# A change to a kernel

A Trainium2 kernel in raw Bass. Each change is traced through the code before it is run; then its result is given, and at the end why.

## The inputs

From the reference program:

~~~python
D_MODEL = 1024
BATCH = 1
SEQ = 256
DEPTH = 1
RWKV_HEADS = 8
RWKV_HD = 64
RWKV_W = RWKV_HEADS * RWKV_HD
DECAY_LORA = 64
ICLR_LORA = 64
VRES_LORA = 32
GATE_LORA = 128
LNX_EPS = 64e-5
SB_HEADS = 8
SB_HD = 64
SB_W = SB_HEADS * SB_HD
SB_BLOCK = 128
MEM_LEN = 256
MEM_HEADS = 4
MEM_HD = 128
MEM_W = MEM_HEADS * MEM_HD
N_BRANCH = 3
BRANCH_W = 512
D_FF = 2816
CONV_W = 3
NORM_EPS = 1e-6
RWKV_SPLITS = (RWKV_W, RWKV_W, RWKV_W, DECAY_LORA, ICLR_LORA, GATE_LORA)
RWKV_COLS = sum(RWKV_SPLITS)
IN_COLS = RWKV_COLS + 3 * SB_W + MEM_W + N_BRANCH * D_MODEL
DEPTH_2 = 2
N_A = DEPTH_2 // 2
N_B = DEPTH_2 - N_A
M_HEADS = 4
M_DQK = 128
M_DV = D_MODEL // M_HEADS
M_CHUNK = 64
M_SPLITS = [M_HEADS * M_DQK, 2 * M_HEADS * M_DQK, 2 * M_HEADS * M_DQK + M_HEADS * M_DV,
            2 * M_HEADS * M_DQK + 2 * M_HEADS * M_DV, 2 * M_HEADS * M_DQK + 2 * M_HEADS * M_DV + M_HEADS]
M_IN = 2 * M_HEADS * M_DQK + 2 * M_HEADS * M_DV + 2 * M_HEADS
A_HEADS = 8
MOBA_TOPK = 3
def setup_inputs(seed=0):
    out = dict(first_inputs(seed))
    for name, value in second_inputs(seed + 1).items():
        if name != "x":
            out[name + "_2"] = value
    return out
def setup_inputs(seed=0):
    import zlib
    import numpy as np
    out = dict(_drawn_inputs(seed))
    spreads = {}
    factors = {'decay_w2': 6.812,
     'iclr_a0': 4.123,
     'k_k': 4.18,
     'k_a': 2.86,
     'lnx_g': 3.355,
     'lnx_b': 8.0,
     'sb_q_norm_g': 6.12,
     'sb_k_norm_g': 5.764,
     'mem_norm_g': 8.0,
     'mem_q_norm_g': 8.0,
     'mem_k_norm_g': 8.0,
     'conv_b': 3.658,
     'a_h_norm_2': 5.182,
     'kv_norm_2': 8.0,
     'k_norm_2': 8.0,
     'b_norm_2': 8.0,
     'b_q_norm_2': 8.0,
     'f_conv_b_2': 6.134}
    for name, (base, spread) in spreads.items():
        noise = np.random.default_rng([zlib.crc32(name.encode()), seed]).standard_normal(out[name].shape)
        drawn = base * np.exp(spread * noise) if base else spread * noise
        out[name] = __import__('jax').numpy.asarray(drawn.astype(out[name].dtype))
    for name, factor in factors.items():
        out[name] = (out[name] * factor).astype(out[name].dtype)
    return out
~~~

## The kernel

This version passes the check below. Parts that the changes do not touch are left out, as marked.

~~~python
from contextlib import ExitStack
import concourse.bass as bass
from concourse import mybir
import numpy as np
F32 = mybir.dt.float32
F32R = mybir.dt.float32r
ALU = mybir.AluOpType
ACT = mybir.ActivationFunctionType
AX = mybir.AxisListType
P = 128
T = 256
TT = T // P
# ... lines 13 to 17 left out
CH = 64
# ... lines 19 to 36 left out
CONSTS = [("ones", P), ("eps", 2), ("ident", P), ("bones", P), ("mask4", 4 * P), ("lev", 6 * CH), ("idc", CH), ("rev", P),
# ... lines 38 to 47 left out
def constants():
    c = np.zeros((P, NCON), np.float32)
    def put(name, a):
        at, k = CCOL[name]
        c[:a.shape[0], at:at + k] = a
    i = np.arange(P)
    s, t = i[:, None], i[None, :]
    same = (s // CH) == (t // CH)
    put("ident", np.eye(P))
# ... lines 57 to 60 left out
    lev = []
    for m in (1, 2, 4, 8, 16, 32):
        off = (s // (2 * m) == t // (2 * m)) & ((s // m) % 2 == 1) & ((t // m) % 2 == 0)
        level = np.eye(P) - off
        lev.append(np.concatenate([level[:CH, :CH], level[CH:, CH:]], 0))
    put("lev", np.concatenate(lev, 1))
    put("idc", (s % CH == np.arange(CH)[None, :]) * 1.0)
# ... lines 68 to 72 left out
    half = 16
# ... lines 74 to 76 left out
    cos[:half] = cos[half:2 * half] = np.cos(ang)
    sin[:half] = sin[half:2 * half] = np.sin(ang)
# ... lines 79 to 81 left out
    for m in range(half):
        rot[m + half, m] = -1.0
        rot[m, m + half] = 1.0
    put("rot", rot)
    put("scan", np.tile((np.arange(T) % CH != 0) * 1.0, (P, 1)))
# ... lines 87 to 96 left out
assert ORDER[2] == 0
LIN = ([f"rw{u}" for u in range(7)] + ["sq0", "sq1", "sk0", "sk1", "sv0", "sv1", "mq0", "mq1",
       "mk0", "mk1", "mv0", "mv1"] + [f"br{m}.{n}" for m, n in BR]
       + [f"wo{u}" for u in range(4)] + ffn_units(0)
       + ["lq0", "lq1", "lk0", "lk1", "lv00", "lv01", "lv10", "lv11", "lo0", "lo1", "lo2", "lo3"]
       + [f"aw{u}" for u in range(4)] + ffn_units(1)
       + [f"bq{u}" for u in range(4)] + [f"bk{u}" for u in range(4)] + ["bv00", "bv01", "bv10", "bv11"]
       + [f"as{h}" for h in range(8)] + [f"bo{u}" for u in range(4)] + ffn_units(2))
def slot_ends():
    ends, blocks = {}, 0
    for i, n in enumerate(LIN):
        if n.startswith("as"):
            continue
        token = n in ("sv0", "sv1", "mv0", "mv1") or n[:2] in ("lv", "bv")
        blocks += 12 if n.startswith("br") else KF if n.startswith("down") else 2 * KD
        ends[n] = -(-blocks // SLOT)
        if token and n[-1] == "1":
            ends[LIN[i - 1]] = ends[n]
    return ends
SLOT_END = slot_ends()
B0 = SLOT_END["mv1"]
B1 = B0 + KD * 3 * 12 // SLOT
SM = (["rx", "rm", "dl0", "al0", "dl1", "al1", "gl0", "gl1", "kn0", "kn1",
       "sqn0", "sqn1", "skn0", "skn1"] + [f"z{h}" for h in range(8)] + ["bon0", "bon1"]
      + [f"cs{h}" for h in range(8)] + ["mqn0", "mqn1", "mkn0", "mkn1", "so0", "so1", "ms0", "ms1", "so2", "so3"])
# ... lines 122 to 131 stand in the diff
SM += ["y0", "y1"] + ["mean0", "mean1", "var0", "var1"]
SM += ["r2", "r3", "gt", "gcol"]
SM += ["mb0", "sc0", "mb1", "sc1", "dn0", "nm0", "mb2", "sc2", "dn1", "nm1", "hn0", "mb3", "sc3",
       "dn2", "nm2", "hn1", "dn3", "nm3", "hn2", "hn3", "r4", "r5"]
SM += [f"b{_n}{u}" for _n in ("qr", "qn", "kr", "kn") for u in range(4)]
for _h in range(9):
    SM += ([f"at{_h}"] if _h < 8 else []) + ([f"ao{_h - 1}"] if _h else [])
SM += ["r6"]
def program(nc, ins, out):
    ctx = ExitStack()
    with ctx:
        sems = {}
        def sem(name):
# ... lines 145 to 158 stand in the diff
        def free(name):
            r, i = unit[name]
            return sem(f"free{r}{i % 4}")
        def freed(name):
            return free(name), unit[name][1] // 4 + 1
        KB = 256
        ARENA = 206
        MID = 104.5
        arena = ctx.enter_context(nc.sbuf_tensor("arena", [P, int(MID * KB)], F32))
        arena2 = ctx.enter_context(nc.sbuf_tensor("arena2", [P, int((ARENA - MID) * KB)], F32))
        start = nc.sbuf_base - int(ARENA * KB) * 4
        places = [(4 * i, 4 * i + 4) for i in range(RING + HRING)] + [
            (62.5, 78.5), (78.5, 104.5), (104.5, 160.5), (160.5, 206)]
        rounded = [nc.alloc_sbuf_tensor_at(f"rounded{i}", [P, int((b - a) * KB)], F32R,
                                           offset=start + int(a * 1024)) for i, (a, b) in enumerate(places)]
        def view(kb, c, n, off=0):
            at = int(kb * KB) + off
            half = int(MID * KB)
            assert at >= half or at + c * n <= half
            v = arena[:, at:at + c * n] if at < half else arena2[:, at - half:at - half + c * n]
# ... lines 179 to 181 left out
        con1 = view(48, 1, NCON1)
        par = view(57.75, 1, NPAR)
        assert NCON1 <= 9.75 * KB and NPAR <= 2.75 * KB
# ... lines 185 to 193 left out
        T2 = view(base + 12, 2, 512)
# ... lines 195 to 203 left out
        LT = view(r0 + 28, 16, CH)
# ... lines 205 to 228 left out
        sqm = [view(r0 + at, 2, T) for at in (8, 10, 28, 30)]
# ... lines 230 to 232 left out
        X = view(base, 2, 512)
        XC = view(z1 + 40.5, 2, 512)
        XT = view(z1 + 32, 16, P)
# ... lines 236 to 256 left out
        assert z1 + 45.5 <= ARENA
# ... lines 258 to 285 left out
        def cst(name, rows=P):
            at, k = CCOL[name]
            if at >= NCON1:
                return con2[0:rows, at - NCON1:at - NCON1 + k]
            return con1[0:rows, at:at + k]
        def pcol(name, i=0, rows=P):
            return par[0:rows, PCOL[name] + i:PCOL[name] + i + 1]
        ident, ones, bones = cst("ident"), cst("ones"), cst("bones")
        eps6, epsln = con1[:, CCOL["eps"][0]:CCOL["eps"][0] + 1], con1[:, CCOL["eps"][0] + 1:CCOL["eps"][0] + 2]
        omm = small[:, 0:14]
        PRE = SLOT_END["mv1"] + 3
        H_AT = ((), (0,), (1,), (2, 3), (4, 5), (6, 7), ())
        UPS = KF
        def fr(ap):
            first = ap.tensor.name == arena.name
            row = int(MID * KB) if first else int((ARENA - MID) * KB)
            part_, at = ap.offset // row, ap.offset % row + (0 if first else int(MID * KB))
            for (a, b), place in zip(places, rounded):
                if a * KB <= at < b * KB:
                    w = int((b - a) * KB)
                    return bass.AP(tensor=place, offset=part_ * w + at - int(a * KB),
                                   ap=[[w, ap.ap[0][1]]] + [list(x) for x in ap.ap[1:]])
            raise AssertionError(at / KB)
        def both(x, k):
            a, b = fr(x[0][:, k, :]), fr(x[1][:, k, :])
            assert a.tensor.name == b.tensor.name
# ... lines 312 to 317 left out
        def bc(ap, n):
            return ap.unsqueeze(1).to_broadcast([ap.shape[0], n, ap.shape[1]])
        def ready(eng, name, n=1):
            eng.wait_ge(sem(name), n)
        def up_loop(eng, body, first, last=None):
# ... lines 323 to 330 left out
        block = ctx.enter_context(nc.Block())
        @block.sync
        def _(sp):
            nslots = ins["w"].shape[0]
            assert nslots % RING == 0
            def slot(i, j):
                sp.dma_start(ring[j], ins["w"][bass.ds(i * RING + j, 1), :, :]
                             .rearrange("a p n -> p (a n)")).then_inc(sem(f"w{j}"), 16)
            slot(0, 0)
# ... lines 340 to 342 left out
            for j in range(1, RING):
                slot(0, j)
            def branch_slot(s):
                at = []
                for q in (2 * (s - B0), 2 * (s - B0) + 1):
                    m, n = BR[q // 3]
                    h = 3 * (3 * m + ORDER.index(n)) + q % 3
                    at.append((B0 + h // 2) * P * SLOT * P + h % 2 * 512)
                assert at[1] > at[0]
                sp.dma_start(ring[s % RING].rearrange("p (a n) -> p a n", a=2),
                             bass.AP(tensor=ins["w"].tensor, offset=at[0],
                                     ap=[[SLOT * P, P], [at[1] - at[0], 2], [1, 512]]))\
                    .then_inc(sem(f"w{s % RING}"), 16)
            i1 = -(-B1 // RING)
            for s in range(RING, i1 * RING):
                sp.wait_ge(sem("slots_used"), s - RING + 1)
                if B0 <= s < B1:
                    branch_slot(s)
                else:
                    slot(s // RING, s % RING)
            with sp.Fori(i1, nslots // RING) as i:
                for j in range(RING):
                    sp.wait_ge(sem("slots_used"), i * RING + (j - RING + 1))
                    slot(i, j)
            ready(sp, "x_final", KD)
            sp.dma_start(out, xT).then_inc(sem("stored"), 16)
# ... lines 369 to 375 stand in the diff
                    ins_.then_inc(sem("slots_used"), 1)
                    state["inc"] = False
                return ins_
            def weights(n):
                s, b = state["slot"], state["blk"]
                if b == 0:
                    pe.wait_ge(sem("w_rest"), s + 1)
                    state["inc"] = s > 0
                state["blk"] = b + n
                if state["blk"] == SLOT:
                    state["slot"], state["blk"] = s + 1, 0
                c = slice(b * P, (b + n) * P)
                return fr(upper[s % HRING][:, c]), fr(ring[s % RING][:, c])
            def mm3(o, w, x, start, stop, turn=False, shared=False):
                for n, (a, b) in enumerate(((0, 0), (1, 0), (0, 1))):
                    l, m = (x[b], w[a]) if turn else (w[a], x[b])
                    last = mm(o, l, m, start and n == 0, stop and n == 2, shared)
                return last
            def part(x, *at):
                return fr(x[0][at]), fr(x[1][at])
            def open_(name):
                r, i = unit[name]
                assert state[r] == i, (name, i, state[r])
# ... lines 399 to 405 stand in the diff
                for n, name in enumerate(names):
                    o = open_(name)
                    for m in range(2):
                        for k in range(nk):
                            w = weights(1)
                            if wait and n == 0 and m == 0:
                                pe.wait_ge(sem(wait), k + 1)
                            last = mm3(o[:, m * T:(m + 1) * T], w, part(src, slice(0, P), k), k == 0, k == nk - 1)
                    close(last, name)
            def mm_sum(o, w, x, k, start, stop):
                mm(o[:, :], w[0], both(x, k), start, False)
                return mm(o[:, 0:T], w[1], fr(x[0][:, k, :]), False, stop)
            def project_sum(names, src, nk=KD, ready_k=None):
                for n, name in enumerate(names):
                    o = open_(name)
                    for k in range(nk):
                        w = weights(1)
                        if ready_k and n == 0:
                            ready_k(k)
                        last = mm_sum(o, w, src, k, k == 0, k == nk - 1)
                    close(last, name)
            def project_first(name, src, wait, per=1):
                o = open_(name)
                assert state["blk"] == 0
                w = [[], []]
                for m in range(2):
                    w[m] = [weights(1) for k in range(KD)]
                    if m:
                        state["inc"] = False
# ... lines 435 to 439 left out
                for m in range(2):
                    for k in range(6, KD):
                        if m == 0:
                            ready(pe, wait, k // per + 1)
                        elif k == 6:
                            state["inc"] = True
# ... lines 446 to 448 left out
            def project_tok(names, src, wait=None, ks=range(KD)):
                o = [bank(n) if ks[0] else open_(n) for n in names]
# ... lines 451 to 465 left out
            def reduce_pairs(names, lhs, src, s, n0=0):
                for u, name in enumerate(names):
# ... lines 468 to 508 left out
            def mem_tok(ks):
                o = [bank(n) for n in ("mv0", "mv1")]
# ... lines 511 to 518 left out
            def sb_scores(c):
# ... lines 520 to 522 left out
                for n, b in enumerate((0, 64)):
                    mm(o[n][:, 0:T], sbqk[b:b + 64, 4 + c, 0:P], sbqk[b:b + 64, c, :], True, True)
                for n, b in enumerate((0, 64)):
# ... lines 526 to 548 left out
            project_mem("mk0", True)
# ... lines 550 to 552 left out
            project_mem("mk1", False)
            for h in range(4, 8):
                sb_sums(h)
            open_("mv0")
            open_("mv1")
            mem_tok(range(2))
            for u, name in enumerate(("mqn0", "mqn1", "mkn0", "mkn1")):
# ... lines 560 to 573 left out
            def mem_turn(h):
                o = open_(f"mt{h}")
                ready(pe, "mem_p", h + 1)
                for m in range(2):
                    for t in range(TT):
                        last = nc.tensor.transpose(o[:, (2 * m + t) * P:(2 * m + t + 1) * P],
                                                   mP[:, h % 2, t * T + m * P:t * T + (m + 1) * P], ident)
# ... lines 581 to 588 left out
            def turned(t, n):
# ... lines 590 to 592 left out
                for c in range(4):
                    last = nc.tensor.transpose(o[:, c * P:(c + 1) * P], src[:, c, t * P:(t + 1) * P], ident)
# ... lines 595 to 615 left out
            mem_values(3)
            turned(0, "v")
            turned(0, "b")
            ARv = AR.rearrange("p (a c) n -> p a c n", a=2)
            for i in range(0, 16, 2):
                t, c = i // 8, i % 8 // 2
                o = [open_(f"qd{i}"), open_(f"qd{i + 1}")]
                ts = slice(t * P, (t + 1) * P)
                for n, b in enumerate((0, 64)):
                    mm(o[n][:, 0:T], K1[b:b + 64, c, ts], ARv[b:b + 64, :, c, ts], True, True)
                for n, b in enumerate((0, 64)):
                    close(mm(o[n][:, T:2 * T], LC[b:b + 64, c, ts], ARv[b:b + 64, :, c, ts], True, True),
                          f"qd{i + n}")
            for t in range(TT):
                o = open_(f"mm{t}")
                pe.wait_ge(*freed(f"tr{t}.v"))
                for h in range(8):
                    if h % 4 == 0:
                        pe.wait_ge(*freed(f"qd{t * 8 + h + 3}"))
                    last = mm(o[:, h * 64:(h + 1) * 64], quadA[:, t * 8 + h, P:2 * P],
# ... lines 636 to 673 stand in the diff
                o = open_(f"ut{t}")
                pe.wait_ge(*freed(f"l5t{t}"))
                pe.wait_ge(*freed(f"tr{t}.a"))
                for h in range(8):
                    b = 64 * (h % 2)
                    last = mm(o[b:b + 64, h // 2 * P:(h // 2 + 1) * P], tok[:, t * 4 + 3, h * 64:(h + 1) * 64],
                              XTt(t * 8 + h), True, True)
                close(last, f"ut{t}")
                o = open_(f"zz{t}")
                pe.wait_ge(*freed(f"mm{t}"))
                for h in range(8):
                    last = mm(o[:, h * 64:(h + 1) * 64], XTt(t * 8 + h), MM[:, t, h * 64:(h + 1) * 64],
                              True, True)
                close(last, f"zz{t}")
            def branch(u):
                m, n = BR[u]
                o = open_(f"br{m}.{n}")
                for k in range(KD):
                    mm3(o[:, 0:T], weights(1), part(H, slice(0, P), k), k == 0, k == KD - 1)
                if u in (0, 2 * KD):
# ... lines 694 to 698 left out
            for q in range(4):
                t, hs = q // 2, slice(CH * (q % 2), CH * (q % 2) + CH)
                if q:
                    o = open_(f"sa{q}")
                    pe.wait_ge(*freed(f"ut{t}"))
                    ready(pe, "state", q)
# ... lines 705 to 723 left out
            for c in range(4):
                o = open_(f"y{c // 2}") if c % 2 == 0 else o
                for t in range(TT):
# ... lines 727 to 731 left out
                    for q in range(max(2 * t, 1), 2 * t + 2):
                        for b in (0, 64):
                            last = mm(o[b:b + 64, to + q % 2 * CH:to + q % 2 * CH + CH], ST[q][:, c, b:b + 64],
                                      AR[:, 4 + c, q * CH:(q + 1) * CH], False, q == 2 * t + 1)
# ... lines 736 to 748 left out
            def ffn(f, rms):
                a0, s0 = unit[f"up{f}.0"][1], state["slot"]
                assert state["blk"] == 0 and state["A"] == a0
                def up(i, j):
                    ai = a0 + j
                    pe.wait_ge(sem(f"freeA{ai % 4}"), i + ai // 4)
                    for m in range(2):
                        s = s0 + 2 * j + m
                        pe.wait_ge(sem("w_rest"), i * 8 + (s + 1))
                        state["inc"] = True
                        for k in range(KD):
                            c = slice(k * P, (k + 1) * P)
                            last = mm3(psA[ai % 4][:, m * T:(m + 1) * T],
# ... lines 762 to 771 left out
                state["slot"], state["A"] = s0 + 2 * UPS, a0 + UPS
# ... lines 773 to 790 left out
            for t in range(TT):
                last = mm(o[:, t * 4:t * 4 + 4], rowG[0:4, t * P:(t + 1) * P], ident[0:4, 0:4], True, True)
# ... lines 793 to 823 left out
            def gate_half(u, m):
                name = f"lo{u}"
                o = open_(name) if m == 0 else bank(name)
# ... lines 827 to 871 left out
            def scores(h):
# ... lines 873 to 875 left out
                mm(o[:, 0:P], ident, cst("negC")[:, 0:P], False, True)
                mm(o[:, P:3 * P], aq[:, h, P:T], ak[:, h, :], True, False)
                close(mm(o[:, 2 * P:3 * P], ident, cst("negC")[:, 2 * P:3 * P], False, True), f"as{h}")
# ... lines 879 to 882 left out
            def turn(h):
                o = open_(f"at{h}")
                ready(pe, "a_p", h + 1)
                for b, s in enumerate((0, 1, 2)):
                    last = nc.tensor.transpose(o[:, b * P:(b + 1) * P], aP[:, h % 3, s * P:(s + 1) * P], ident)
                close(last, f"at{h}")
            def values(h):
                o = open_(f"ao{h}")
                pe.wait_ge(*freed(f"at{h}"))
# ... lines 892 to 907 left out
            assert state["A"] == len(LIN) and state["B"] == len(SM)
            assert state["slot"] == ins["w"].shape[0] and state["blk"] == 0
        @block.scalar
        def _(act):
# ... lines 912 to 916 left out
            def split_one(s, use):
                act.wait_ge(sem(f"w{s % RING}"), use * 16)
                A(fr(upper[s % HRING]), ring[s % RING], ACT.Copy).then_inc(sem("w_upper"), 1)
# ... lines 920 to 927 left out
            def take(name):
                if name in SLOT_END:
                    split_to(SLOT_END[name] + 2)
                act.wait_ge(*full(name))
                return bank(name)
            def upper_of(tag, src, dst, n=KD, w=1, k0=0):
                for k in range(k0, n):
                    ready(act, f"{tag}_f", k + 1)
                    A(fr(dst[:, k * w:(k + 1) * w, :]), src[:, k * w:(k + 1) * w, :], ACT.Copy)\
                        .then_inc(sem(f"{tag}_upper"), 1)
            def release(ins_, name):
                ins_.then_inc(free(name), 1)
            def A(o, i, f, **kw):
                return nc.scalar.activation(o, i, f, **kw)
# ... lines 942 to 945 left out
            def gained(tag, g, units, x):
                per = KD // len(units)
                for u, name in enumerate(units):
                    split_to(SLOT_END[name] + 2)
                    ready(act, x, u + 1)
                    for k in range(per * u, per * u + per):
                        A(fr(GX[tag][0][:, k, :]), xT[:, k, :], ACT.Copy, scale=pcol(g, k))\
# ... lines 953 to 955 left out
            def inverse_root(names, dst, n, s, slots=0):
                for u, name in enumerate(names):
                    release(A(dst[:, 2 * u:2 * u + 2, :], take(name)[:, :], ACT.Ln, bias=eps6,
                              scale=1.0 / n), name)
                split_to(slots)
                for u, name in enumerate(names):
                    act.wait_ge(*freed(name))
                    c = dst[:, 2 * u:2 * u + 2, :]
                    A(c, c, ACT.Exp, scale=-0.5).then_inc(sem(s), 1)
            act.dma_start(con1[:, 0:NCON0], ins["con"][:, 0:NCON0]).then_inc(sem("ld_con"), 16)
# ... lines 966 to 969 left out
            for k in range(KD):
                act.wait_ge(sem(f"ld_x{k // 4}"), 16)
                A(fr(xgH[:, k, :]), xT[:, k, :], ACT.Copy, scale=pcol("n1", k)).then_inc(sem("xg_upper"), 1)
# ... lines 973 to 983 left out
            def shift_own(u):
                act.wait_ge(*freed(f"rw{u}"))
                for m in range(2):
                    c = 2 * u + m
                    A(pb[:, c, :], raw[:, u % 2, m * T:(m + 1) * T], ACT.Copy, scale=omm[:, c:c + 1])\
                        .then_inc(sem("shift1"), 1)
            for u in range(7):
                split_to(min(SLOT_END[f"rw{u}"] + 4, 16))
                shift_own(u)
                for k in H_AT[u]:
                    ready(act, "h_x_f", k + 1)
                    A(fr(HH[:, k, :]), HL[:, k, :], ACT.Copy).then_inc(sem("h_x_upper"), 1)
                if u == 3:
                    act.dma_start(con1[:, NCON0:NCON1], ins["con"][:, NCON0:NCON1]).then_inc(sem("ld_con1"), 16)
# ... lines 998 to 1000 left out
            def copy2(name, dst):
                release(A(dst, take(name)[:, :], ACT.Copy), name)
# ... lines 1003 to 1005 left out
            copy2("sq0", sbqk[:, 0:2, :])
            copy2("sq1", sbqk[:, 2:4, :])
            split_to(21)
            for name, dst, b in (("dl", SG, "w0"), ("al", AA, "a0")):
                for u in range(2):
                    o = take(f"{name}{u}")
                    for m in range(2):
                        c = 2 * u + m
                        last = A(dst[:, c, :], o[:, m * T:(m + 1) * T], ACT.Sigmoid, bias=pcol(b, c))
                        if m == 0:
                            last.then_inc(sem("act_aux"), 1)
                    release(last, f"{name}{u}")
            copy2("gl0", GT[:, 0:2, :])
            copy2("gl1", GT[:, 2:4, :])
# ... lines 1020 to 1022 left out
            copy2("sk0", sbqk[:, 4:6, :])
# ... lines 1024 to 1029 left out
            copy2("sk1", sbqk[:, 6:8, :])
            for k in range(KD):
                ready(act, "h_m_f", k + 1)
                A(fr(memH[:, k:k + 1, :]), memT(k), ACT.Copy).then_inc(sem("h_m_upper"), 1)
            copy2("sv0", sbv[:, 0, :])
            copy2("sv1", sbv[:, 1, :])
            inverse_root(("sqn0", "sqn1", "skn0", "skn1"), sqs, 64, "sb_inv", SLOT_END["sv1"] + 3)
            copy2("mq0", mqk[:, 0:2, :])
            copy2("mq1", mqk[:, 2:4, :])
# ... lines 1039 to 1051 left out
            def sb_out(c):
                release(A(ys[:, 4 + c, :], take(f"so{c}")[:, 0:T], ACT.Copy), f"so{c}")
            soft_log(0)
            soft_log(1)
            copy2("mk0", mqk[:, 4:6, :])
            sb_exp(0)
            copy2("mk1", mqk[:, 6:8, :])
            split_to(SLOT_END["mv1"])
            sb_exp(1)
            for u, name in enumerate(("mqn0", "mqn1", "mkn0", "mkn1")):
# ... lines 1062 to 1065 left out
            for u, name in enumerate(("mqn0", "mqn1", "mkn0", "mkn1")):
                act.wait_ge(*freed(name))
                A(sqm[u], sqm[u], ACT.Exp, scale=-0.5).then_inc(sem("mem_inv"), 1)
            def mem_exp(h):
                ready(act, "mem_max", h + 1)
                o = take(f"ms{h}")
                for t in range(TT):
# ... lines 1073 to 1075 left out
                    if t == 0:
                        last.then_inc(sem("act_aux"), 1)
                release(last, f"ms{h}")
            def mem_out(h):
                release(A(ys[:, 8 + h, :], take(f"mo{h}")[:, 0:T], ACT.Copy), f"mo{h}")
            def token_copy(t, n):
                release(A(tok[:, 4 * t + "vbka".index(n), :], take(f"tr{t}.{n}")[:, :], ACT.Copy,
# ... lines 1083 to 1085 left out
            copy2("mv0", mv[:, 0, :])
            copy2("mv1", mv[:, 1, :])
            sb_out(2)
            sb_out(3)
            copy2("mt0", mPT[:, 0, :])
            mem_exp(2)
            token_copy(1, "b")
            copy2("mt1", mPT[:, 1, :])
            mem_out(0)
            mem_exp(3)
            token_copy(1, "a")
            copy2("mt2", mPT[:, 0, :])
            mem_out(1)
            token_copy(0, "a")
            copy2("mt3", mPT[:, 1, :])
            mem_out(2)
            mem_out(3)
            token_copy(0, "b")
            split_to(PRE)
            for t in range(TT):
# ... lines 1106 to 1121 stand in the diff
                name = "br%d.%d" % BR[u]
                if u >= 2:
                    act.wait_ge(*freed("br%d.%d" % BR[u - 2]))
                A(sgm[:, u % 2, :], take(name)[:, 0:T], ACT.Sigmoid).then_inc(sem("gate"), 1)
            def merged_upper(m):
                ready(act, "merged", m + 1)
                A(fr(mgH[:, m, :]), mg[:, m, :], ACT.Copy).then_inc(sem("merged_upper"), 1)
            for u in range(3):
                gate_of(u)
            for u in range(2):
                copy2(f"y{u}", YT[:, 2 * u:2 * u + 2, :])
            gate_of(3)
            gate_of(4)
            for u in range(2):
                release(A(YQ[:, 2 * u:2 * u + 2, :], take(f"var{u}")[:, :], ACT.Ln, bias=epsln,
                          scale=1.0 / 64), f"var{u}")
            act.wait_ge(*freed("var0"))
            act.wait_ge(*freed("var1"))
            A(YQ, YQ, ACT.Exp, scale=-0.5).then_inc(sem("y_inv"), 1)
            gate_of(5)
            gate_of(6)
            ready(act, "ys")
            A(fr(YH[:, 0:4, :]), ys[:, 0:4, :], ACT.Copy).then_inc(sem("ys_upper"), 1)
# ... lines 1145 to 1150 left out
            def ffn(f, rms_, g, xready):
# ... lines 1152 to 1155 left out
                assert split[0] == s0 + 2
                split_to(s0 + 4)
                a0 = unit[f"up{f}.0"][1]
# ... lines 1159 to 1188 left out
                def last(i, j):
                    up(i, j)
                    ready(act, "act_tail", 2 * f + 1)
                    A(fr(AH[:, UPS - 1, :]), gv[:, j % 2, :], ACT.Copy).then_inc(sem("act_tail"), 1)
# ... lines 1193 to 1196 left out
            for k in range(KD):
                A(wgate[:, k, :], wgate[:, k, :], ACT.Copy, scale=pcol("an", k)).then_inc(sem("wg_n"), 1)
# ... lines 1199 to 1209 left out
            for a in range(2):
                for t in range(TT):
                    copy2(f"lv{a}{t}", lv[:, t, a * 512:(a + 1) * 512])
            def gate(u):
                act.wait_ge(*full(f"lo{u}"))
                release(A(og[:, 2 * u:2 * u + 2, :], bank(f"lo{u}")[:, :], ACT.Sigmoid), f"lo{u}")
# ... lines 1216 to 1231 left out
            def hr_upper(h):
                ready(act, "hr_f", h + 1)
                c = slice(2 * h, 2 * h + 2)
                A(fr(hrH[:, c, :]), hr[:, c, :], ACT.Copy).then_inc(sem("hr_upper"), 1)
# ... lines 1236 to 1238 left out
            step(A(small[:, 88:96], take("gcol")[:, 0:8], ACT.Copy))
            A(small[:, 96:97], small[:, 88:89], ACT.Copy).then_inc(free("gcol"), 1)
# ... lines 1241 to 1270 left out
            def copies(names, dst):
                for n, d in zip(names, dst):
                    copy2(n, d)
            pair = [slice(2 * u, 2 * u + 2) for u in range(4)]
            for x, g in (("q", "bq"), ("k", "kn")):
                A(cosg[x], cst("cos"), ACT.Copy, scale=pcol(g)).then_inc(sem("a_rot"), 1)
                A(rotg[x], cst("rot"), ACT.Copy, scale=pcol(g)).then_inc(sem("a_rot"), 1)
# ... lines 1278 to 1284 left out
            def a_exp(h):
                ready(act, "a_max", h + 1)
                if h >= 3:
                    act.wait_ge(*freed(f"at{h - 3}"))
                for t in range(TT):
                    s = slice(t * P, 3 * P if t else P)
                    last = A(aP[:, h % 3, s], bank(f"as{h}")[:, s], ACT.Exp,
                             bias=small[:, 56 + 2 * h + t:57 + 2 * h + t], scale=P ** -0.5,
                             accum_out=small[:, 72 + 2 * h + t:73 + 2 * h + t])
                    last.then_inc(free(f"as{h}") if t else sem("act_aux"), 1)
# ... lines 1295 to 1298 left out
            for h in range(9):
                if h < 8:
                    release(A(aPT[:, h % 2, :], take(f"at{h}")[:, 0:384], ACT.Copy), f"at{h}")
                if h < 6:
                    a_exp(h + 2)
                if h:
                    o = take(f"ao{h - 1}")[:, 0:T]
                    A(fr(aoH[:, h - 1, :]), o, ACT.Copy).then_inc(sem("ao_upper"), 1)
                    release(A(ao[:, h - 1, :], o, ACT.Copy), f"ao{h - 1}")
# ... lines 1308 to 1311 left out
        def _(pool):
# ... lines 1313 to 1320 left out
            def square(tag, dst, src, u):
                c = slice(2 * u, 2 * u + 2)
                mul(dst[:, c, :], src, src).then_inc(sem(f"sq_{tag}"), 1)
                if u:
                    ready(pool, f"sq_{tag}", 2 * u)
                    nc.gpsimd.tensor_tensor(dst[:, 0:2, :], dst[:, 0:2, :], dst[:, c, :], ALU.add)\
# ... lines 1327 to 1355 left out
            for u, name in enumerate(("mq0", "mq1", "mk0", "mk1")):
# ... lines 1357 to 1360 left out
            for g in range(4):
# ... lines 1362 to 1364 left out
                for n in range(2):
                    h = slice(n * CH, n * CH + CH)
                    nc.gpsimd.tensor_tensor(LT[h, 4 * g:4 * g + 4, :], quadA[h, 4 * g:4 * g + 4, h],
                                            bc(cst("idc")[h], 4), ALU.add).then_inc(sem("LT"), 1)
                    ready(pool, "LT", 2 * g + n + 1)
            nc.gpsimd.memset(XT, 0.0).then_inc(sem("XT0"), 1)
            pool.wait_ge(*full("l5p1"))
# ... lines 1372 to 1418 left out
            for x, src in (("q", aq), ("k", ak)):
                for u in range(4):
# ... lines 1421 to 1423 left out
                    mul(atm[x][:, s, :], src[:, s, :], bc(cosg[x], 2)).then_inc(sem("a_cos"), 1)
# ... lines 1425 to 1431 left out
        def _(dve):
# ... lines 1433 to 1452 left out
            def take(name):
                if name in SLOT_END:
                    split_to(SLOT_END[name] + 2)
                dve.wait_ge(*full(name))
                return bank(name)
            def release(ins_, name):
                ins_.then_inc(free(name), 1)
            V = nc.vector
            def tt(o, a, b, op):
                return V.tensor_tensor(o, a, b, op)
            def stt(o, a, s, b, op0, op1):
                return V.scalar_tensor_tensor(out=o, in0=a, scalar=s, in1=b, op0=op0, op1=op1)
            def norm(tag, name, src, dst, g, sd):
                dve.wait_ge(*freed(name))
                step(V.reciprocal(sd, sd))
                gains(tag, src, dst, g, sd, range(KD))
            def gains(tag, src, dst, g, sd, ks):
                for k in ks:
                    stt(dst[:, k, :], src[:, k, :], pcol(g, k), sd, ALU.mult, ALU.mult)\
# ... lines 1472 to 1483 left out
            def scaled(u):
# ... lines 1485 to 1488 left out
                release(tt(raw[:, u % 2, :].rearrange("p (m n) -> p m n", m=2),
                           o.rearrange("p (m n) -> p m n", m=2), bc(rstd, 2), ALU.mult), f"rw{u}")
# ... lines 1491 to 1561 left out
            def head_norm(inv, dst, tag, g, n0=0):
                for u in range(4):
                    c = slice(2 * u, 2 * u + 2)
                    ready(dve, f"{tag}_inv", n0 + u + 1)
                    stt(dst[:, c, :], dst[:, c, :], g[u], inv[:, c, :], ALU.mult, ALU.mult)\
# ... lines 1567 to 1591 left out
            split_to(SLOT_END["mk0"] + 2)
            less(0)
            split_to(SLOT_END["mk1"] + 2)
            less(1)
            split_to(SLOT_END["mv1"])
# ... lines 1597 to 1601 left out
            def mem_max(h):
                o = take(f"ms{h}")
                mx = small[:, 16 + 2 * h:18 + 2 * h]
                step(V.tensor_reduce(mx, o.rearrange("p (t n) -> p t n", t=2), AX.X, ALU.max))
# ... lines 1606 to 1613 left out
                V.tensor_scalar(mP[:, h % 2, T:2 * T], mP[:, h % 2, T:2 * T], rs[:, 1:2], None, ALU.mult)\
                    .then_inc(sem("mem_p"), 1)
            def token_copy(t, n):
                release(V.tensor_copy(tok[:, 4 * t + "vbka".index(n), :], take(f"tr{t}.{n}")[:, :]), f"tr{t}.{n}")
            mem_max(0)
            mem_max(1)
            mem_scaled(0)
            mem_scaled(1)
            mem_max(2)
            token_copy(1, "v")
            mem_scaled(2)
            mem_max(3)
            token_copy(1, "k")
            mem_scaled(3)
            token_copy(0, "k")
            token_copy(0, "v")
            def by_pair(ap):
                return ap.rearrange("p (n m k) -> p n m k", n=2, m=2)
            for i in range(16):
                release(tt(QM[:, :, i * T:(i + 1) * T].rearrange("p m (n k) -> p n m k", n=2),
# ... lines 1634 to 1654 stand in the diff
            def merge(u):
                m, n = BR[u]
                name = f"br{m}.{n}"
                o = take(name)
                ready(dve, "gate", u + 1)
                g = sgm[:, u % 2, :]
                if n == ORDER[0]:
                    release(tt(mg[:, m, :], g, o[:, T:2 * T], ALU.mult), name)
                    dve.wait_ge(*freed(name))
                    return
                release(tt(prod, g, o[:, T:2 * T], ALU.mult), name)
                dve.wait_ge(*freed(name))
                if n:
                    step(tt(mg[:, m, :], mg[:, m, :], prod, ALU.add))
                else:
                    tt(mg[:, m, :], mg[:, m, :], prod, ALU.add).then_inc(sem("merged"), 1)
                    ready(dve, "merged", m + 1)
            ready(dve, "zeros", 2)
            for q in range(4):
                t, hs = q // 2, slice(CH * (q % 2), CH * (q % 2) + CH)
                if q == 0:
# ... lines 1676 to 1681 left out
                if q < 3:
                    o = take(f"st{q}")[:, 0:T].rearrange("p (c n) -> p c n", c=4)
                    for r in (0, 64):
                        rs = slice(r, r + 64)
                        d = ST[q + 1][rs, :, rs]
                        gate = GG[rs, :, q * CH + CH - 1:q * CH + CH].to_broadcast([64, 4, 64])
# ... lines 1688 to 1699 left out
                    V.memset(small[:, 123:124], 0.0).then_inc(sem("state"), 1)
# ... lines 1701 to 1726 left out
            def residual_sum(names, s, tag=None, g=None):
                for k, name in enumerate(names):
# ... lines 1729 to 1737 left out
            def residual(names, s, tag=None, g=None):
                for u, name in enumerate(names):
# ... lines 1740 to 1756 left out
            def ffn(f, rms_, g, s, tag, g2):
                a0, s0 = unit[f"up{f}.0"][1], SLOT_END[f"up{f}.0"] - 2
                assert split[0] == s0 + 2
                split_to(s0 + 4)
                def first(j):
# ... lines 1762 to 1767 left out
                    release(tt(ub[:, j % 2, :].rearrange("p (m n) -> p m n", m=2),
                               psA[ai % 4].rearrange("p (m n) -> p m n", m=2), bc(rstd, 2), ALU.mult),
# ... lines 1770 to 1776 left out
                def up(i, j):
# ... lines 1778 to 1780 left out
                    tt(ub[:, j % 2, :].rearrange("p (m n) -> p m n", m=2),
                       psA[ai % 4].rearrange("p (m n) -> p m n", m=2), bc(rstd, 2), ALU.mult)\
# ... lines 1783 to 1813 left out
            for n, name in enumerate(("lq0", "lq1", "lk0", "lk1")):
                release(stt(lqk[:, 2 * n:2 * n + 2, :], take(name).rearrange("p (c n) -> p c n", c=2),
                            P ** -0.5 if n < 2 else 1.0, bc(rstd, 2), ALU.mult, ALU.mult), name)
# ... lines 1817 to 1842 left out
            def weighted(h):
                if h >= 2:
                    dve.wait_ge(*full(f"nm{h - 2}"))
# ... lines 1846 to 1904 left out
            for u in range(4):
                release(tt(aq[:, 2 * u:2 * u + 2, :], take(f"bq{u}").rearrange("p (c n) -> p c n", c=2),
                           bc(rstd, 2), ALU.mult), f"bq{u}")
            def rope(x, dst, n0, end):
                for u in range(4):
# ... lines 1910 to 1913 left out
                    release(tt(dst[:, c, :], o.rearrange("p (c n) -> p c n", c=2), bc(cst("sin"), 2), ALU.mult), name)
                    split_to(min(split[0] + 1, end))
                    dve.wait_ge(*freed(name))
                    mark(tt(dst[:, c, :], dst[:, c, :], atm[x][:, c, :], ALU.add))
            def head_scaled(x, dst, n0):
                settle()
                for u in range(4):
                    c = slice(2 * u, 2 * u + 2)
                    ready(dve, "a_inv", n0 + u + 1)
                    tt(dst[:, c, :], dst[:, c, :], asq[x][:, c, :], ALU.mult).then_inc(sem("a_rope"), 1)
# ... lines 1924 to 1931 left out
            def a_max(h):
                o = take(f"as{h}")
                mark(V.tensor_reduce(small[:, 40 + 2 * h:41 + 2 * h], o[:, 0:P], AX.X, ALU.max))
                mark(V.tensor_reduce(small[:, 41 + 2 * h:42 + 2 * h], o[:, P:3 * P], AX.X, ALU.max))
# ... lines 1936 to 1966 left out
def kernel(**inputs):
# ... lines 1968 to 2005 left out
    for f, (cw, cb, swap) in enumerate(((a["conv_w"][0], a["conv_b"][0], False),
# ... lines 2007 to 2024 left out
~~~

## The check

Each version is built for the chip and then run in the instruction-level simulator with its race detector on. The run must end, and the outputs must be finite and agree with the reference within bounds. A version can fail by a data race, a semaphore race, a deadlock, NaN or inf, wrong values, a read of memory that it has not written, or a refusal by the build. The simulator fills memory that was never written with NaN and refuses most reads of bytes that still belong to an earlier tile.

## Change 1, to the kernel above

~~~diff
--- before.py
+++ after.py
@@ -122,10 +122,12 @@
 SM += ["mt0", "ms2", "tr1.v", "tr1.b", "mt1", "mo0", "ms3", "tr1.k", "tr1.a", "mt2", "mo1", "tr0.k", "tr0.a", "mt3",
        "mo2", "mo3", "tr0.v", "tr0.b"]
 SM += [f"qd{i}" for i in range(16)] + [f"mm{t}" for t in range(TT)]
-SM += [f"l0x{g}" for g in range(2)] + [f"l0t{g}" for g in range(2)]
-for _l in range(1, 6):
-    SM += [f"l{_l}p{g}" for g in range(2)]
-    SM += [n for g in range(2) for n in (([f"l{_l}x{g}"] if _l < 5 else []) + [f"l{_l}t{g}"])]
+LEV = [f"l{l}{n}{g}" for l, n in [(0, "x"), (1, "p"), (0, "t")] + [
+    q for l in range(1, 5) for q in ((l, "x"), (l, "t"), (l + 1, "p"))] + [(5, "t")] for g in range(2)]
+def turned_half(l, i):
+    return i // 4 % 2 if l % 2 else i % 2
+def among(l, i):
+    return i % 4 if l % 2 else i % 8 // 2
 SM += [n for t in range(TT) for n in (f"ut{t}", f"zz{t}")]
 for _q in range(4):
     SM += ([f"sa{_q}"] if _q else []) + ([f"st{_q}"] if _q < 3 else [])
@@ -145,14 +147,21 @@
             if name not in sems:
                 sems[name] = ctx.enter_context(nc.semaphore(name))
             return sems[name]
-        psA = [ctx.enter_context(nc.psum_tensor(f"psA{i}", [P, 512], F32)) for i in range(4)]
-        psB = [ctx.enter_context(nc.psum_tensor(f"psB{i}", [P, 512], F32)) for i in range(4)]
+        banksA = ctx.enter_context(nc.psum_tensor("psA", [P, 4 * 512], F32))
+        banksB = ctx.enter_context(nc.psum_tensor("psB", [P, 4 * 512], F32))
+        psA, psB = [[b[:, 512 * i:512 * i + 512] for i in range(4)] for b in (banksA, banksB)]
         unit = {n: ("A", i) for i, n in enumerate(LIN)}
         unit.update({n: ("B", i) for i, n in enumerate(SM)})
-        assert len(unit) == len(LIN) + len(SM)
+        unit.update({n: ("C", i) for i, n in enumerate(LEV)})
+        assert len(unit) == len(LIN) + len(SM) + len(LEV)
         def bank(name):
             r, i = unit[name]
             return (psA if r == "A" else psB)[i % 4]
+        def two_banks(name):
+            i = unit[name][1] % 4
+            at = unit["ut0"][1] if i >= 2 else 0
+            at = (at // 2 + i) % 2 * 1024
+            return (banksB if i >= 2 else banksA)[:, at:at + 1024].rearrange("p (b n) -> p b n", b=2)
         def full(name):
             r, i = unit[name]
             return sem(f"full{r}{i % 4}"), i // 4 + 1
@@ -369,7 +378,7 @@
             sp.wait_ge(sem("stored"), 16)
         @block.tensor
         def _(pe):
-            state = {"slot": 0, "blk": 0, "A": 0, "B": 0, "inc": False}
+            state = {"slot": 0, "blk": 0, "A": 0, "B": 0, "C": 0, "inc": False}
             def mm(o, l, r, start, stop, shared=False):
                 ins_ = nc.tensor.matmul(o, l, r, start=start, stop=stop, skip_group_check=shared)
                 if state["inc"]:
@@ -399,7 +408,7 @@
                 state[r] += 1
                 if i >= 4:
                     pe.wait_ge(free(name), i // 4)
-                return bank(name)
+                return two_banks(name) if r == "C" else bank(name)
             def close(ins_, name):
                 ins_.then_inc(full(name)[0], 1)
             def project(names, src, wait=None, nk=KD):
@@ -636,38 +645,81 @@
                               tok[:, t * 4, h * 64:(h + 1) * 64], True, True)
                 close(last, f"mm{t}")
             halves = (slice(0, CH), slice(CH, P))
-            def chunks(o, left, right):
-                for i in range(8):
-                    for h in halves:
-                        last = mm(o[h, i * CH:(i + 1) * CH], left(h, i), right(h, i), True, True)
-                return last
-            def at(x, g):
-                return lambda h, i: x[h, g, i * CH:(i + 1) * CH]
-            def lower(g):
-                return lambda h, i: LT[h, 8 * g + i, :]
-            def unit_(h, i):
-                return ident[h, h]
-            for g in range(2):
+            corners = ((0, 0), (1, 1), (0, 1), (1, 0))
+            def tile(x, half, b, g, k):
+                n = g * T + k * CH
+                return x[halves[half], b, n:n + CH]
+            def lower(a, i):
+                return LT[halves[a], i, :]
+            def inverse(l, a, i):
+                n = max(l, 1)
+                return tile(X, a, turned_half(n, i), i // 8, among(n, i))
+            def inverse_t(l, a, i):
+                if l == 0:
+                    return tile(XC, turned_half(1, i), a, i // 8, i % 4)
+                return tile(XC, turned_half(l + 1, i), turned_half(l, i), i // 8, 2 * a + i // 2 % 2)
+            def factor(l, a, i):
+                return tile(T2, turned_half(l, i), a, i // 8, among(l, i))
+            def order(g, corner):
+                at = [[(a, i) for i in range(8 * g, 8 * g + 8) for a in range(2) if corner(a, i) == c] for c in corners]
+                return [q for k in range(8) for cell in at for q in cell[k:k + 1]]
+            def first_inverse(g):
                 o = open_(f"l0x{g}")
                 ready(pe, "LT", 4 * g + 4)
-                close(chunks(o, lower(g), unit_), f"l0x{g}")
-            for g in range(2):
+                for a, i in order(g, lambda a, i: (a, a)):
+                    last = mm(tile(o, a, turned_half(1, i), 0, among(1, i)), lower(a, i),
+                              ident[halves[a], halves[a]], True, True)
+                close(last, f"l0x{g}")
+            def first_inverse_t(g):
                 o = open_(f"l0t{g}")
                 pe.wait_ge(*freed(f"l0x{g}"))
-                close(chunks(o, at(X, g), unit_), f"l0t{g}")
+                for a, i in order(g, lambda a, i: (a, turned_half(1, i))):
+                    last = mm(tile(o, turned_half(1, i), a, 0, i % 4), inverse(0, a, i),
+                              ident[halves[a], halves[a]], True, True)
+                close(last, f"l0t{g}")
+            def level_factor(l, g):
+                o = open_(f"l{l}p{g}")
+                pe.wait_ge(*freed(f"l{l - 1}x{g}"))
+                for a, i in order(g, lambda a, i: (a, turned_half(l, i))):
+                    last = mm(tile(o, turned_half(l, i), a, 0, among(l, i)), lower(a, i), inverse(l - 1, a, i),
+                              True, True)
+                close(last, f"l{l}p{g}")
+            def level_inverse(l, g):
+                o = open_(f"l{l}x{g}")
+                pe.wait_ge(*freed(f"l{l}p{g}"))
+                pe.wait_ge(*freed(f"l{l - 1}t{g}"))
+                for a, i in order(g, lambda a, i: (turned_half(l, i), a)):
+                    last = mm(tile(o, a, turned_half(l, i), 0, among(l, i)), inverse_t(l - 1, a, i), factor(l, a, i),
+                              True, True)
+                close(last, f"l{l}x{g}")
+            def level_inverse_t(l, g):
+                o = open_(f"l{l}t{g}")
+                pe.wait_ge(*freed(f"l{l}p{g}"))
+                pe.wait_ge(*freed(f"l{l - 1}t{g}"))
+                for a, i in order(g, lambda a, i: (turned_half(l, i), turned_half(l + 1, i) if l < 5 else a)):
+                    if l < 5:
+                        d = tile(o, turned_half(l + 1, i), turned_half(l, i), 0, 2 * a + i // 2 % 2)
+                    else:
+                        d = tile(o, a, turned_half(l, i), 0, i % 4)
+                    last = mm(d, factor(l, a, i), inverse_t(l - 1, a, i), True, True)
+                close(last, f"l{l}t{g}")
+            for name in ("mk0", "mk1", "mv0", "mv1"):
+                pe.wait_ge(*freed(name))
+            first_inverse(0)
+            first_inverse(1)
+            for name in ("qd14", "qd15", "mm0", "mm1"):
+                pe.wait_ge(*freed(name))
             for l in range(1, 6):
                 for g in range(2):
-                    o = open_(f"l{l}p{g}")
-                    pe.wait_ge(*freed(f"l{l - 1}x{g}"))
-                    close(chunks(o, lower(g), at(X, g)), f"l{l}p{g}")
+                    level_factor(l, g)
+                if l == 1:
+                    for g in range(2):
+                        first_inverse_t(g)
+                if l < 5:
+                    for g in range(2):
+                        level_inverse(l, g)
                 for g in range(2):
-                    pe.wait_ge(*freed(f"l{l}p{g}"))
-                    pe.wait_ge(*freed(f"l{l - 1}t{g}"))
-                    if l < 5:
-                        o = open_(f"l{l}x{g}")
-                        close(chunks(o, at(XC, g), at(T2, g)), f"l{l}x{g}")
-                    o = open_(f"l{l}t{g}")
-                    close(chunks(o, at(T2, g), at(XC, g)), f"l{l}t{g}")
+                    level_inverse_t(l, g)
             def XTt(i):
                 return XT[:, i, :]
             for t in range(TT):
@@ -1106,16 +1158,27 @@
                 copy2(f"mm{t}", MM[:, t, :])
             act.wait_ge(*freed("bon1"))
             A(fr(YH[:, 4:12, :]), ys[:, 4:12, :], ACT.Copy).then_inc(sem("ys_upper"), 1)
+            def copy_group(name, g, dst):
+                act.wait_ge(*full(f"{name}{g}"))
+                c = slice(g * T, (g + 1) * T)
+                release(A(dst[:, :, c], two_banks(f"{name}{g}")[:, :, 0:T], ACT.Copy), f"{name}{g}")
             for g in range(2):
-                copy2(f"l0t{g}", XC[:, g, :])
+                copy_group("l0t", g, XC)
             for l in range(1, 5):
+                copy_group(f"l{l}x", 1, X)
                 for g in range(2):
-                    copy2(f"l{l}t{g}", XC[:, g, :])
+                    copy_group(f"l{l}t", g, XC)
             ready(act, "XT0")
             for g in range(2):
-                o = take(f"l5t{g}").rearrange("p (i n) -> p i n", i=8)
-                A(XT[0:CH, 8 * g:8 * g + 8, 0:CH], o[0:CH], ACT.Copy).then_inc(sem("act_aux"), 1)
-                release(A(XT[CH:P, 8 * g:8 * g + 8, CH:P], o[CH:P], ACT.Copy), f"l5t{g}")
+                act.wait_ge(*full(f"l5t{g}"))
+                for a in range(2):
+                    h = slice(CH * a, CH * a + CH)
+                    o = two_banks(f"l5t{g}")[h, :, 0:T].rearrange("p b (k n) -> p b k n", k=4)
+                    d = XT[h, 8 * g:8 * g + 8, h].rearrange("p (b k) n -> p b k n", b=2)
+                    last = A(d, o, ACT.Copy)
+                    if a == 0:
+                        last.then_inc(sem("act_aux"), 1)
+                release(last, f"l5t{g}")
             for t in range(TT):
                 copy2(f"zz{t}", ZZ[:, t, :])
             def gate_of(u):
@@ -1634,21 +1697,23 @@
                            by_pair(take(f"qd{i}")[:, :]), by_pair(cst("mask4")), ALU.mult), f"qd{i}")
             def lev(l):
                 at = CCOL["lev"][0] + l * CH
-                return bc(con1[:, at:at + CH], 8)
-            def eight(ap):
-                return ap.rearrange("p (i n) -> p i n", i=8)
+                return con1[:, at:at + CH].unsqueeze(1).unsqueeze(1).to_broadcast([P, 2, 4, CH])
+            def group(x, g):
+                return x[:, :, g * T:(g + 1) * T].rearrange("p b (k n) -> p b k n", k=4)
+            def masked(name, g, dst, l):
+                dve.wait_ge(*full(f"{name}{g}"))
+                release(tt(group(dst, g), group(two_banks(f"{name}{g}"), 0), lev(l), ALU.mult), f"{name}{g}")
             for g in range(2):
-                release(tt(eight(X[:, g, :]), eight(take(f"l0x{g}")[:, :]), lev(0), ALU.mult), f"l0x{g}")
+                masked("l0x", g, X, 0)
             split_to(PRE)
             ready(dve, "ys_upper", 1)
             tt(fr(ys[:, 4:12, :]), ys[:, 4:12, :], rd(YH[:, 4:12, :]), ALU.subtract).then_inc(sem("ys_split"), 1)
             for l in range(1, 6):
                 for g in range(2):
-                    release(tt(eight(T2[:, g, :]), eight(take(f"l{l}p{g}")[:, :]), lev(l), ALU.mult),
-                            f"l{l}p{g}")
+                    masked(f"l{l}p", g, T2, l)
                 if l < 5:
-                    for g in range(2):
-                        release(V.tensor_copy(X[:, g, :], take(f"l{l}x{g}")[:, :]), f"l{l}x{g}")
+                    dve.wait_ge(*full(f"l{l}x0"))
+                    release(V.tensor_copy(X[:, :, 0:T], two_banks(f"l{l}x0")[:, :, 0:T]), f"l{l}x0")
             for t in range(TT):
                 release(V.tensor_copy(UT[:, :, t * P:(t + 1) * P], take(f"ut{t}").rearrange("p (c n) -> p c n", c=4)),
                         f"ut{t}")
~~~

### Trace

1. Hunks in order.
 - SM loses 32 level names. A new list `LEV` holds them, with helpers `turned_half` and `among`.
 - PSUM becomes two tensors of four banks. `psA`/`psB` become slices, ring "C" is added with semaphores `fullC0..3` and `freeC0..3`, and `two_banks` is new.
 - PE `state` gains "C", and `open_` returns two banks for it.
 - The PE level matmuls are rewritten over X, XC, T2, LT and ident with a new tile layout.
 - ACT copies `l*t*` and `l{l}x1`, and scatters `l5t` into XT.
 - DVE masks `l0x` and `l*p`, and copies only `l{l}x0`.

2. LEV order against issue order. The pairs are l0x, l1p, l0t, l1x, l1t, l2p, l2x, l2t, ..., l4x, l4t, l5p, l5t: 16 pairs, 32 units. PE calls `first_inverse(0)` and `(1)`, then for l=1 factor, `first_inverse_t`, inverse, inverse_t. For l=2..4 it calls p, x, t, and for l=5 p, t. The indices are l0x0=0, l1p0=2, l0t0=4, l1x0=6, l1t0=8, l2p0=10, l5p0=28, l5t1=31. The `assert state[r] == i` holds throughout.

3. Which banks does C use, and who held them? Counting SM: 42 names to `so3`, 18 more to `tr0.b` (60), 16 qd (76), 2 mm (78), so `ut0`=78. For i%4=2, (39+2)%2=1 gives B banks 2,3. For 3, (39+3)%2=0 gives B banks 0,1. For 0 and 1 the halves of A are used. The last B users are qd14=74 (bank 2), qd15=75 (3), mm0=76 (0) and mm1=77 (1). PE waits for all four after the two `l0x` groups, which use only A. The last A users are mk0=15, mk1=16, mv0=17, mv1=18, one per bank, all waited for before `first_inverse(0)`. Entry is closed.

4. Leaving the C ring. `ut0` (bank 2) and `zz0` (79, bank 3) follow `pe.wait_ge(*freed("l5t0"))`, and l5t0=30 sits on banks 2,3. `ut1` (80) and `zz1` (81) are banks 0,1, behind `freed("l5t1")`. The A banks were last used by l5p0 (28) and l5p1 (29), and `level_inverse_t(5,g)` waits for their release. The branch units come later in PE order. Closed.

5. Ring semaphores. l0t0 (4) waits freeC0>=1, from DVE's `l0x0`. l1t0 (8) waits freeC0>=2, from ACT. l2p0 (10) waits freeC2>=2, from DVE's `l1x0`. Different engines increment one semaphore, but a unit opens only after its predecessor on that slot was freed, so the increments are strictly ordered. Full counts come from PE alone. Closed.

6. Can the engines wait on each other? ACT order: mm0, mm1, YH, l0t0, l0t1, l1x1, l1t0, l1t1, l2x1 and so on. DVE: l0x0, l0x1, the ys split after `ys_upper`, l1p0, l1p1, l1x0, l2p0. PE needs mm freed before l1p, and ACT gives that without needing a level. PE needs l1p and l0t for l1x; DVE and ACT reach both. Each queue follows PE's order of closes, and at l=5 DVE does p while ACT does t. No cycle.

7. Layout. With i's low bits b2 b1 b0, `turned_half` is b2 for odd l and b0 for even l; `among` is the other two bits.
 - X(l): half a, block th(l), slot among(l). It is written by `level_inverse(l)` and read by `inverse(l)`. Level 0 uses n=1 on both sides.
 - T2(l): half th(l), block a. `level_factor` writes the same indices.
 - XC(l): half th(l+1), block th(l), slot 2a+b1. th(l+1) and th(l) are b2 and b0 in some order, so the map is one to one. Level 0 uses half th(1), block a, slot i%4 on both sides.
 - Middle trip, l=2, i=5, a=1: th(2)=1, among=2, th(3)=1. `factor` reads T2 half 1, block 1, slot 2; `inverse_t(1)` reads XC half th(2)=1, block th(1)=1, slot 2; X goes to half 1, block 1, slot 2, and level 3 reads exactly that.
 - l=5 goes to half a, bank i//4%2, slot i%4. ACT's `"p (b k) n"` with b=2 gives i=4b+k.
 Each matmul's operands share a partition half: factor a/a, inverse th(l)/th(l), transpose th(l)/th(l).

8. Algebra. lhsT.T @ rhs gives lower.T X for the factor, X T2 for the inverse since XC is the transpose, and T2.T XC for the transpose, as before. Factors now also sit in the other half, so does the mask fit? `lev` stacks two diagonal 64-blocks whose pattern has period 2m<=64, so both halves hold the same values. `ident[h,h]` is a 64x64 identity either way. Closed.

9. Row tiles and banks. The Trainium skill's PSUM page says two TensorE writes from different row tiles of one tiling mode into one bank and quadrant raise a collision. Factor: row a, bank a. Inverse and transpose: row th(l), bank th(l). First transpose: row a, bank a. So row tile equals bank. `first_inverse` puts both row tiles in bank th(1), but row a writes half a, so the quadrants differ. The same page cites AWS's stricter guide, which keeps different row tiles off one bank, so this is the one residual point; the removed `chunks` wrote in this way. `start=True` clears bits, not data, and nothing accumulates. `order` yields 2x8 or 4x4 pairs, 16 either way, so every slot is written.

10. SBUF hazards. X g at level l is written after full l{l}x{g}, and PE reads the old X in factor(l) and, at level 1, also in `first_inverse_t`. All those matmuls precede the close, and the skill's TensorE page says matmuls complete in program order. T2 g is rewritten after full l{l+1}p{g}, which follows inverse_t(l). XC g is rewritten after full l{l}t{g}; the matmuls still running read the other g's columns. X g=1 changes writer from DVE to ACT, chained through freed l0x1, l1p1 and full l1x1. The first T2 write now precedes l0t, yet PE has waited for mm0 and mm1, and DVE for `ys_upper`. The pool's wait on full `l5p1` still follows every LT read. What that wait guards is left out.

11. Operands. `masked` uses [P,2,4,64], three free dimensions, as `by_pair` already does, with one PSUM and one SBUF input. Two-bank reads by one instruction are stated as allowed on the errata page. ACT's XT write is [64,2,4,64], fp32. Every matmul output is 64 columns inside one bank. PSUM is 2 x 8 KiB = 16 KiB, exactly full. Off-diagonal tiles start at partition 0 or 64, legal row and column positions.

12. Same-bank reads by two engines: DVE's l1x0 (6) and ACT's l1x1 (7) are on different pairs, as are all units live at once. Eight semaphores are added; the total cannot be formed from the printed lines.

13. Weighing: no fault found. The riskiest new access is the reuse of A and B banks by ring C beside the old rings. The waits on mk0..mv1 and qd14..mm1 close its entry, and `freed("l5t{t}")` before `ut{t}` closes its exit. The remaining risk is in left-out users of renamed helpers and in the shared bank in `first_inverse`. The forecast is a pass.

Verdict before the run: it passes the check (chance of passing: 84 in 100).

### Result

The version passed the check.

## Why change 1 passed

A near version failed with a data race:

~~~text
PsumBankConflict: PSUM bank conflict (core 0): PE WRITE(psB) and the earlier Activation READ(psB) both use PSUM bank 6, partitions 0-31, and nothing orders them: the earlier instruction is Activation instruction #188 and engine PE is only synchronized with Activation instructions through #187.
Prior Instruction I-8475 : ACT Activation wait:S[fullC3]>=8 out=[dt.float32@arena2_set+23552:[[25984, 64], [128, 8], [1, 64]]] in=[dt.float32@psB_set+1024:[[2048, 64], [512, 2], [1, 256]], 0, 1, 0] func=ActivationFunctionType.Copy  update:S[act_aux]++1
[cut]
~~~

From that version to this one:

~~~diff
--- before.py
+++ after.py
@@ -160,5 +160,5 @@
         def two_banks(name):
             i = unit[name][1] % 4
-            at = unit["ut0"][1] + 2 if i >= 2 else 0
+            at = unit["ut0"][1] if i >= 2 else 0
             at = (at // 2 + i) % 2 * 1024
             return (banksB if i >= 2 else banksA)[:, at:at + 1024].rearrange("p (b n) -> p b n", b=2)
~~~

The weak point is where ring C hands its banks back to ring B. `ut0` is unit 78, so it uses `psB[2]`, and of the two `l5t` units PE waits only for `freed("l5t0")` before it. `at = unit["ut0"][1] if i >= 2 else 0` gives (39+2)%2=1 for C slot 2. `l5t0` (30) therefore holds B banks 2,3 and `l5t1` (31) holds 0,1. `ut0`/`zz0` follow the release of `l5t0`, and `ut1`/`zz1` follow that of `l5t1`.

With `+ 2`, (40+2)%2=0 swaps the pairs and puts `l5t1` on B banks 2,3. The message shows an Activation read at `psB_set+1024` behind `fullC3` >= 8, and 31//4+1=8 identifies `l5t1`. Bank 6 is `psB[2]`. PE is ordered only through Activation #187, likely the release of `l5t0`. The message names no PE unit; `ut0` is the likely writer.

The deciding rule is in the message: a PE write and an Activation read of one bank and partitions need an order. The Trainium skill's PSUM page agrees and gives the error as `PSUM_COLLISION` on hardware. The near version also risks overwriting `l5t1` before it is copied; that effect on a chip was not run.

The trace in hindsight. The forecast was right. Step 4 decided it: "l5t0=30 sits on banks 2,3", with `ut1`/`zz1` on 0,1 behind `l5t1`. Its numbers rest on step 3's `ut0`=78, which recounts as 42+18+16+2. The near run confirms that the pairing of pairs with exits matters. The pass settles the doubts about renamed helpers in left-out lines and the semaphore total. Step 9's shared bank in `first_inverse`, two row tiles in different quadrants, stays open for the chip under the stricter AWS wording; not run there. Step 10 left open what the pool's wait on `l5p1` guards, since those lines are left out.

To carry over. When a new ring borrows PSUM banks from an old one, compute the bank of its last units and of the old ring's next units, and check that each next unit waits for the release of the unit that really held its bank.
